# A change to a kernel

A Trainium2 kernel in Tile for eight cores. Each change is traced through the code before it is run; then its result is given, and at the end why.

## The inputs

From the reference program:

~~~python
D_MODEL = 2048
BATCH = 1
SEQ = 256
DEPTH = 2
HEAD_DIM = 128
N_Q_HEADS = 12
N_KV_HEADS = 4
GROUP = N_Q_HEADS // N_KV_HEADS
N_MEM_HEADS = 4
MEM_LEN = 256
WINDOW = 128
SW_BLOCK = 128
MOBA_BLOCK = 256
MOBA_TOPK = 3
MOBA_Q_CHUNK = 16
D_FF = 4 * D_MODEL
N_A_LAYERS = DEPTH // 2
N_B_LAYERS = DEPTH - N_A_LAYERS
ALPHA = (2 * DEPTH) ** 0.25
BETA = (8 * DEPTH) ** -0.25
LN_EPS = 1e-5
NEG_INF = -1e30
Q_W = N_Q_HEADS * HEAD_DIM
KV_W = N_KV_HEADS * HEAD_DIM
MQ_W = N_MEM_HEADS * HEAD_DIM
MIX_W = Q_W + MQ_W
IN_A_W = Q_W + 2 * KV_W + MQ_W
kernel_name = "yoco_swa_sink_moba_memory_deepnorm"
_drawn_inputs = setup_float32
def setup_float32(seed: int = 0) -> dict:
    key = jax.random.key(0)
    ks = jax.random.split(key, 12)
    nrm = jax.random.normal
    s = D_MODEL ** -0.5
    x = nrm(ks[0], (BATCH, SEQ, D_MODEL), jnp.float32)
    mem = nrm(ks[1], (BATCH, MEM_LEN, D_MODEL), jnp.float32)
    col_a = jnp.concatenate([jnp.ones((Q_W + KV_W,)), jnp.full((KV_W,), BETA),
                             jnp.ones((MQ_W,))]).astype(jnp.float32)
    w_in_a = nrm(ks[2], (N_A_LAYERS, D_MODEL, IN_A_W), jnp.float32) * s * col_a
    sinks_a = nrm(ks[3], (N_A_LAYERS, N_Q_HEADS), jnp.float32) * 0.5
    w_q_b = nrm(ks[4], (N_B_LAYERS, D_MODEL, MIX_W), jnp.float32) * s
    col_kv = jnp.concatenate([jnp.ones((KV_W,)), jnp.full((KV_W,), BETA)]).astype(jnp.float32)
    w_kv_shared = nrm(ks[5], (D_MODEL, 2 * KV_W), jnp.float32) * s * col_kv
    col_m = jnp.concatenate([jnp.ones((MQ_W,)), jnp.full((MQ_W,), BETA)]).astype(jnp.float32)
    w_mem_kv = nrm(ks[6], (DEPTH, D_MODEL, 2 * MQ_W), jnp.float32) * s * col_m
    w_o = nrm(ks[7], (DEPTH, MIX_W, D_MODEL), jnp.float32) * (MIX_W ** -0.5) * BETA
    w_up = nrm(ks[8], (DEPTH, D_MODEL, D_FF), jnp.float32) * s
    w_down = nrm(ks[9], (DEPTH, D_FF, D_MODEL), jnp.float32) * (D_FF ** -0.5) * BETA
    ln_g = 1.0 + 0.02 * nrm(ks[10], (DEPTH, 2, D_MODEL), jnp.float32)
    ln_b = 0.02 * nrm(ks[11], (DEPTH, 2, D_MODEL), jnp.float32)
    return {"x": x, "mem": mem, "w_in_a": w_in_a, "sinks_a": sinks_a, "w_q_b": w_q_b,
            "w_kv_shared": w_kv_shared, "w_mem_kv": w_mem_kv, "w_o": w_o,
            "w_up": w_up, "w_down": w_down, "ln_g": ln_g, "ln_b": ln_b}
def setup_float32(seed=0):
    import zlib
    import numpy as np
    out = dict(_drawn_inputs(seed))
    spreads = {}
    factors = {'mem': 4.319, 'sinks_a': 8.0, 'w_mem_kv': 3.655}
    for name, (base, spread) in spreads.items():
        noise = np.random.default_rng([zlib.crc32(name.encode()), seed]).standard_normal(out[name].shape)
        drawn = base * np.exp(spread * noise) if base else spread * noise
        out[name] = __import__('jax').numpy.asarray(drawn.astype(out[name].dtype))
    for name, factor in factors.items():
        out[name] = (out[name] * factor).astype(out[name].dtype)
    return out
def setup_inputs():
    return {k: jnp.asarray(v).astype(jnp.bfloat16) for k, v in setup_float32(0).items()}
~~~

## The kernel

This version passes the check below.

~~~python
import numpy as np
import ml_dtypes
import concourse.bass as bass
from concourse import mybir
BF = mybir.dt.bfloat16
F32 = mybir.dt.float32
ALU = mybir.AluOpType
ACTF = mybir.ActivationFunctionType
ALPHA = 4.0 ** 0.25
EPS = 1e-5
SCALE = 128.0 ** -0.5
GROUPS = [list(range(8))]
DEPTH_Q = 3
KORD = list(range(0, 16, 2)) + list(range(1, 16, 2))
def input_shard_spec():
    c = ("core_a", "core_b", "hbm")
    return {
        "mem": (None, None, c),
        "w_up": (None, None, c),
        "w_down": (None, c, None),
    }
def _tables():
    slopes = (2.0 ** (-8.0 * np.arange(1, 13) / 12.0)).astype(np.float32)
    per = np.zeros((8, 128, 6), np.float32)
    sel = np.zeros((8, 13, 2), np.float32)
    for r in range(8):
        p, par = r // 2, r % 2
        ha = 3 * p + 2 * par
        pair = [slopes[ha], np.float32(0.0) if par else slopes[3 * p + 1]]
        for i in range(2):
            hi = pair[i].astype(ml_dtypes.bfloat16).astype(np.float32)
            per[r, :, 2 * i] = -hi
            per[r, :, 2 * i + 1] = -(pair[i] - hi)
        per[r, :, 4] = 1.0 - par
        per[r, :, 5] = par
        sel[r, ha, 0] = -1.0
        sel[r, 12 if par else 3 * p + 1, 1] = -1.0
    q = np.arange(128)[:, None]
    k = np.arange(128)[None, :]
    neg = -1e33
    cur = np.where(q >= k, -(q - k), neg).astype(np.float32)
    prev_w = np.where(k > q, -(q + 128 - k), neg).astype(np.float32)
    prev_c = (-(q + 128 - k)).astype(np.float32)
    d0 = np.concatenate([cur, np.full((128, 128), neg)], 1)
    dw = np.concatenate([prev_w, cur], 1)
    dc = np.concatenate([prev_c, cur], 1)
    ident = np.eye(128)
    gsel = np.zeros((128, 128))
    gsel[np.arange(128) // 16, np.arange(128)] = 1.0
    cb = np.concatenate([ident, gsel, d0, dw, dc], 1).astype(ml_dtypes.bfloat16)
    tok = np.arange(128) % 16
    bm = (tok[:, None] == tok[None, :]).astype(np.float32) / 2048.0
    return per, sel.astype(ml_dtypes.bfloat16), cb, bm
def kernel(tc, ins, outs):
    nc = tc.nc
    V, S, T, SP, G = nc.vector, nc.scalar, nc.tensor, nc.sync, nc.gpsimd
    per_np, sel_np, cb_np, bm_np = _tables()
    per_d = nc.inline_tensor(per_np, name="tab_per")
    sel_d = nc.inline_tensor(sel_np, name="tab_sel")
    cb_d = nc.inline_tensor(cb_np, name="tab_cb")
    bm_d = nc.inline_tensor(bm_np, name="tab_bm")
    pid = SP.partition_id()
    par = pid % 2
    pr = pid // 2
    prs = {"T": None, "S": None, "V": None}
    for e, eng in (("T", T), ("S", S), ("V", V)):
        prs[e] = eng.snap(eng.partition_id() // 2).with_bounds(min_val=0, max_val=3)
    ha = SP.snap(pid + pr + par).with_bounds(min_val=0, max_val=11)
    x = ins["x"]
    with (
        tc.sbuf_pool(name="w", bufs=1) as wp,
        tc.sbuf_pool(name="act", bufs=1) as ap,
        tc.sbuf_pool(name="wk", bufs=2) as wk,
        tc.psum_pool(name="ps", bufs=1) as ps,
    ):
        paced = []
        def dma(out, in_, cost=1):
            ins_ = SP.dma_start(out=out, in_=in_)
            paced.append(ins_)
            if len(paced) > DEPTH_Q:
                tc.add_manual_dep(
                    ins_.ins,
                    paced[-1 - DEPTH_Q].ins.name,
                    mybir.DependencyInfo(mybir.DependencyClass.Sync, mybir.DependencyReason.DATA),
                    reason="bound the queue ahead of exchanges",
                )
            return ins_
        def load(shape, dt, src, name, pool=ap):
            t = pool.tile(shape, dt, name=name)
            SP.dma_start(out=t[:], in_=src)
            return t
        memn = ap.tile([128, 2, 256], BF, name="memn")
        ident_t = ap.tile([128, 128], BF, name="ident")
        ident = ident_t[:]
        xn = [wk.tile([128, 2048], BF, name="y") for b in range(2)]
        def load_x(eng, b):
            for c in range(2):
                eng.dma_start(
                    out=xn[b][:, 1024 * c : 1024 * c + 1024],
                    in_=x[0, 128 * b : 128 * b + 128, 1024 * c : 1024 * c + 1024],
                )
        S.dma_start(out=ident, in_=cb_d[:, 0:128])
        S.dma_start(out=memn[:], in_=ins["mem"][0].rearrange("(h t) c -> t h c", t=128))
        load_x(S, 0)
        S.preload_act_table_set("natural_log_exp_and_others")
        def load_cols(tile_ap, src2d, off):
            for k in range(2):
                dma(
                    tile_ap[:, 8 * k : 8 * k + 8, :],
                    src2d[1024 * k : 1024 * k + 1024, bass.ds(off, 128)].rearrange("(k j) c -> j k c", j=128),
                )
        WA = ins["w_in_a"][0]
        QB = ins["w_q_b"][0]
        KVB = ins["w_kv_shared"]
        offb_a = SP.snap(128 * (3 * pr + 1) + par * (2560 - 128 - 256 * pr)).with_bounds(min_val=128, max_val=2944)
        offb_b = SP.snap(128 * (3 * pr + 1) + par * (1536 - 128 - 256 * pr)).with_bounds(min_val=128, max_val=1920)
        kvo = SP.snap(128 * pr + 512 * par).with_bounds(min_val=0, max_val=896)
        mo = SP.snap(128 * pr + 512 - 512 * par).with_bounds(min_val=0, max_val=896)
        wq, wkv, wm, wo = [], [], [], []
        wup, wdn = [], []
        def load_qkv(l):
            q_ = [wp.tile([128, 16, 128], BF, name=f"wq{l}{i}", tag=f"wq{i}") for i in range(2)]
            kv_ = wp.tile([128, 16, 128], BF, name=f"wkv{l}", tag="wkv")
            qs, ob = (WA, offb_a) if l == 0 else (QB, offb_b)
            load_cols(kv_, WA if l == 0 else KVB, kvo + 1536 if l == 0 else kvo)
            load_cols(q_[0], qs, 128 * ha)
            load_cols(q_[1], qs, ob)
            wq.append(q_)
            wkv.append(kv_)
        def load_mem(l):
            m_ = wp.tile([128, 16, 128], BF, name=f"wm{l}", tag="wm")
            load_cols(m_, ins["w_mem_kv"][l], mo)
            wm.append(m_)
        def load_wo(l):
            o_ = [wp.tile([128, 2048], BF, name=f"wo{l}{i}", tag=f"wo{i}") for i in range(2)]
            for i, off in enumerate((128 * ha, offb_b)):
                for c in range(2):
                    cs = slice(1024 * c, 1024 * c + 1024)
                    dma(o_[i][:, cs], ins["w_o"][l][bass.ds(off, 128), cs])
            wo.append(o_)
        def load_up(l):
            u_ = []
            for c in range(4):
                halves = []
                for hf in range(2):
                    t = wp.tile([128, 8, 256], BF, name=f"wu{l}{c}{hf}", tag=f"wu{c}{hf}")
                    for k in range(2):
                        r0 = 1024 * hf + 512 * k
                        dma(
                            t[:, 4 * k : 4 * k + 4, :],
                            ins["w_up"][l, r0 : r0 + 512, 256 * c : 256 * c + 256].rearrange("(k j) c -> j k c", j=128),
                        )
                    halves.append(t)
                u_.append(halves)
            wup.append(u_)
        def load_down(l):
            d_ = []
            for n in range(4):
                halves = []
                for hf in range(2):
                    t = wp.tile([128, 4, 512], BF, name=f"wd{l}{n}{hf}", tag=f"wd{n}{hf}")
                    for k in range(2):
                        r0 = 512 * hf + 256 * k
                        dma(
                            t[:, 2 * k : 2 * k + 2, :],
                            ins["w_down"][l, r0 : r0 + 256, 512 * n : 512 * n + 512].rearrange(
                                "(k j) c -> j k c", j=128
                            ),
                        )
                    halves.append(t)
                d_.append(halves)
            wdn.append(d_)
        load_mem(0)
        load_x(SP, 1)
        load_qkv(0)
        per = load([128, 6], F32, per_d[bass.ds(pid, 1), :, :].rearrange("o p c -> (o p) c"), "per")
        sel = load([13, 2], BF, sel_d[bass.ds(pid, 1), :, :].rearrange("o p c -> (o p) c"), "sel")
        sk = ap.tile([13, 1], BF, name="sk")
        G.memset(sk[:], -1e30)
        SP.dma_start(out=sk[0:12, :], in_=ins["sinks_a"].rearrange("o h -> h o"))
        cb = load([128, 896], BF, cb_d[:, 128:1024], "cb")
        gsel = cb[:, 0:128]
        dtab = [cb[:, 128 + 256 * i : 384 + 256 * i] for i in range(3)]
        load_wo(0)
        xtok = x[0].rearrange("t (f n) -> t f n", n=256)
        hown = [
            load([128, 256], BF, xtok[bass.ds(16 * pid + 128 * b, 16), :, :].rearrange("t f n -> f t n"), f"hx{b}")
            for b in range(2)
        ]
        bm = load([128, 128], F32, bm_d[:, :], "bm")
        gb_in = ap.tile([8, 4, 2, 256], BF, name="gb_in")
        SP.dma_start(out=gb_in[:, :, 0, :], in_=ins["ln_g"].rearrange("l i (f n) -> f (l i) n", n=256))
        SP.dma_start(out=gb_in[:, :, 1, :], in_=ins["ln_b"].rearrange("l i (f n) -> f (l i) n", n=256))
        load_up(0)
        load_down(0)
        load_mem(1)
        load_qkv(1)
        load_wo(1)
        load_up(1)
        load_down(1)
        def bank(tag, n, shape, dt=F32):
            return ps.tile(shape, dt, tag=tag, name=tag, bufs=n)
        ev, od = per[:, 4:5], per[:, 5:6]
        recv = [[ap.tile([128, 8, 256], BF, name=f"recv{i}{b}")[:] for b in range(2)] for i in range(2)]
        gath1 = ap.tile([128, 2, 2048], BF, name="gath1")
        gath0 = ap.tile([128, 2, 2048], BF, name="gath0")
        gath = [[g_[:, b, :] for b in range(2)] for g_ in (gath0, gath1)]
        xt = gath1[:].rearrange("p b (k t) -> p (b k) t", t=256)
        memt = ap.tile([128, 8, 2, 256], BF, name="memt")
        memt_f = memt[:].rearrange("p r c t -> p r (c t)")
        rmv = ap.tile([128, 8, 256], BF, name="rmv")
        rkv = [ap.tile([128, 8, 128], BF, name=f"rkv{b}") for b in range(2)]
        bufs = recv[0] + recv[1] + [gath0[:], gath1[:], memt[:], rmv[:], rkv[0][:], rkv[1][:]]
        with tc.collective(replica_groups=GROUPS, shared_outs=bufs, sems=30) as cc:
            sems = list(cc.sems)
            def gather(dst, src, how="R p e -> S p R e", sizes=None):
                s = sems.pop(0)
                inc = cc.remote_dma_broadcast_einops(dst, src, remote_sem=s, repeat=how, sizes=sizes)
                cc.wait_inc(s, inc, acquire=[dst])
            def scatter_chunk(dst, y, n, s):
                return cc.remote_dma_broadcast_einops(
                    dst[32 * n : 32 * n + 32],
                    y[:, 512 * n : 512 * n + 512],
                    remote_sem=s,
                    rearrange="R (S t) (f n) -> S (f t) R n",
                    sizes=dict(t=16, f=2),
                )
            ev_t = {}
            clock = [0.0]
            def sig(name, delay=0.0):
                ev_t[name] = clock[0] + delay
            def run(streams):
                live = [[g, 0.0, None, 0] for g in streams]
                while live:
                    best = None
                    for n, st in enumerate(live):
                        at = st[1]
                        if st[2] is not None:
                            if st[2] not in ev_t:
                                continue
                            at = max(at, ev_t[st[2]])
                        key = (max(at, clock[0]), st[3], n)
                        if best is None or key < best[0]:
                            best = (key, st)
                    (at, _, _), st = best
                    clock[0] = at
                    try:
                        cost, delay, wait, low = next(st[0])
                    except StopIteration:
                        live.remove(st)
                        continue
                    clock[0] += cost
                    st[1:] = [clock[0] + delay, wait, low]
            locked, locked_a = [False], [False]
            def take():
                while locked[0]:
                    yield go(0, 0.1)
                locked[0] = True
            def go(cost=0.0, delay=0.0, wait=None, low=0):
                return cost, delay, wait, low
            slo = ap.tile([128, 2, 2, 128], BF, name="slo")
            def slopes_in():
                for i in range(2):
                    for j in range(2):
                        V.tensor_scalar(slo[:, i, j, :], ident, per[:, 2 * i + j : 2 * i + j + 1], None, ALU.mult)
            def gains_in():
                for i in range(4):
                    pg = bank("m", 2, [128, 512])
                    T.matmul(
                        pg[:], lhsT=gsel[0:8, :], rhs=gb_in[:, i].rearrange("p a n -> p (a n)"), start=True, stop=True
                    )
                    S.copy(gb[:, i].rearrange("p a n -> p (a n)"), pg[:])
            gb = ap.tile([128, 4, 2, 256], BF, name="gb")
            mt = ap.tile([128, 2, 256], BF, name="mt")
            ktb = [ap.tile([128, 2, 128], F32, name=f"ktb{l}") for l in range(2)]
            vb = [ap.tile([128, 2, 128], BF, name=f"vb{l}") for l in range(2)]
            kta = [ap.tile([128, 2, 128], BF, name=f"kta{l}") for l in range(2)]
            va = [ap.tile([128, 2, 128], BF, name=f"va{l}") for l in range(2)]
            for l in range(2):
                G.memset(kta[l][:, 1, :], 0.0)
                G.memset(va[l][:, 1, :], 0.0)
            def x_transpose(b, q):
                pt = bank("acc", 2, [128, 4, 128], BF)
                for i in range(4):
                    kb = 4 * q + i
                    T.transpose(pt[:, i, :], xn[b][:, 128 * kb : 128 * kb + 128], ident)
                dst = xt[:, 4 * q : 4 * q + 4, 128 * b : 128 * b + 128]
                if q % 2:
                    S.copy(dst, pt[:])
                else:
                    V.tensor_copy(dst, pt[:])
            def mem_transpose():
                for c in range(2):
                    pt = bank("m", 2, [128, 2, 128], BF)
                    for h in range(2):
                        T.transpose(pt[:, h, :], memn[:, h, 128 * c : 128 * c + 128], ident)
                    S.copy(mt[:, c, :], pt[:].rearrange("p h t -> p (h t)"))
                gather(memt_f, mt[:].rearrange("p c t -> p (c t)"))
            def ht_view(ap_):
                v = ap_.rearrange("p (c r f t) -> p c f r t", c=2, f=8, r=8)
                return lambda kb: v[:, kb % 2, kb // 2]
            def pick(eng, t, i):
                return t[:, bass.ds(2 * prs[eng] + i, 1), :].rearrange("p o t -> p (o t)")
            def mem_kv(l):
                pk = bank("m", 2, [128, 512])
                for kb in KORD:
                    T.matmul(
                        pk[:, 0:256],
                        lhsT=wm[l][:, kb, :],
                        rhs=memt[:, kb // 2, kb % 2, :],
                        start=kb == KORD[0],
                        stop=kb == KORD[-1],
                    )
                    if kb in (6, 14, 7, 15):
                        yield go(0.5)
                mk = wk.tile([128, 256], BF, name="mk", bufs=1)
                S.copy(mk[:], pk[:, 0:256])
                gather(rmv[:], mk[:])
                V.tensor_scalar(ktb[l][:].rearrange("p h t -> p (h t)"), pk[:, 0:256], od, None, ALU.mult)
            def mem_v(l):
                pv = bank("m", 2, [128, 2, 128], BF)
                for h in range(2):
                    T.transpose(pv[:, h, :], pick("T", rmv, 0)[:, 128 * h : 128 * h + 128], ident)
                V.tensor_scalar(vb[l][:], pv[:], od, None, ALU.mult)
                sig(f"mem{l}", 0.5)
            def kv_proj(l, ht, n):
                pk = bank("m", 2, [128, 512])
                for kb in KORD:
                    T.matmul(pk[:, 0:n], lhsT=wkv[l][:, kb, :], rhs=ht(kb), start=kb == KORD[0], stop=kb == KORD[-1])
                kv = wk.tile([128, 256], BF, name="kv", bufs=1)
                S.copy(kv[:, 0:n], pk[:, 0:n])
                return kv
            def q_proj(l, ht, n, i):
                pq = bank("up", 2, [128, 512])
                for kb in KORD:
                    T.matmul(pq[:, 0:n], lhsT=wq[l][i][:, kb, :], rhs=ht(kb), start=kb == KORD[0], stop=kb == KORD[-1])
                q = wk.tile([128, 256], F32 if i else BF, name=f"q{i}")
                S.activation(q[:, 0:n], pq[:, 0:n], ACTF.Copy, scale=-SCALE)
                return q
            def kv_in(l, b):
                pv = bank("m", 2, [128, 128], BF)
                T.transpose(pv[:], pick("T", rkv[b], 1), ident)
                S.copy(kta[l][:, b, :], pick("S", rkv[b], 0))
                V.scalar_tensor_tensor(ktb[l][:, b, :], pick("V", rkv[b], 0), ev, ktb[l][:, b, :], ALU.mult, ALU.add)
                S.copy(va[l][:, b, :], pv[:])
                V.scalar_tensor_tensor(vb[l][:, b, :], pv[:], ev, vb[l][:, b, :], ALU.mult, ALU.add)
            def bias(l, b):
                tab = dtab[0] if b == 0 else dtab[1 + l]
                pls = []
                for i in range(2):
                    pl = bank("lg", 2, [128, 512])
                    for j in range(2):
                        T.matmul(pl[:, 0:256], lhsT=slo[:, i, j, :], rhs=tab, start=j == 0, stop=False)
                    if l == 0:
                        T.matmul(
                            pl[:, 256:257],
                            lhsT=sk[:].to_broadcast([13, 128]),
                            rhs=sel[:, i : i + 1],
                            start=False,
                            stop=False,
                        )
                    pls.append(pl)
                return pls
            def attn(l, b, qt, q0, pls):
                n = 257 if l == 0 else 256
                while locked_a[0]:
                    yield go(0, 0.1)
                locked_a[0] = True
                if pls is None:
                    pls = bias(l, b)
                kt, vv = (kta[l], ktb[l]), (va[l], vb[l])
                nm = wk.tile([128, 2], F32, name="nm")
                den = wk.tile([128, 2], F32, name="den")
                pe = wk.tile([128, 2, 257], F32, name="pe")
                pn = wk.tile([128, 2, 256], BF, name="pn")
                for i in range(2):
                    T.matmul(
                        pls[i][:, 0:256],
                        lhsT=qt[i][:, q0 : q0 + 128],
                        rhs=kt[i][:].rearrange("p h t -> p (h t)"),
                        start=False,
                        stop=True,
                    )
                for i in range(2):
                    V.tensor_reduce(nm[:, i : i + 1], pls[i][:, 0:n], axis=mybir.AxisListType.X, op=ALU.min)
                    S.activation(
                        pe[:, i, 0:n],
                        pls[i][:, 0:n],
                        ACTF.Exp,
                        bias=nm[:, i : i + 1],
                        scale=-1.0,
                        accum_out=den[:, i : i + 1],
                    )
                for i in range(2):
                    V.reciprocal(den[:, i : i + 1], den[:, i : i + 1])
                    V.tensor_scalar(pn[:, i, :], pe[:, i, 0:256], den[:, i : i + 1], None, ALU.mult)
                yield go(1.1 if l == 0 else 0.7, 2.9)
                locked_a[0] = False
                pt = bank("m", 2, [128, 4, 128], BF)
                pts = wk.tile([128, 4, 128], BF, name="pts")
                for i in range(2):
                    for h in range(2):
                        T.transpose(pt[:, 2 * i + h, :], pn[:, i, 128 * h : 128 * h + 128], ident)
                    if i:
                        V.tensor_copy(pts[:, 2:4, :], pt[:, 2:4, :])
                    else:
                        S.copy(pts[:, 0:2, :], pt[:, 0:2, :])
                yield go(0.4, 0.7)
                at = wk.tile([128, 2, 128], BF, name="at")
                po = bank("m", 2, [128, 2, 128])
                for i in range(2):
                    for h in range(2):
                        T.matmul(po[:, i, :], lhsT=vv[i][:, h, :], rhs=pts[:, 2 * i + h, :], start=h == 0, stop=h == 1)
                S.copy(at[:], po[:])
                yield go(0.4, 0.7)
                return at
            def rows_out(s, b, mm, cost, low):
                y = wk.tile([128, 2048], BF, name="y")
                rv = recv[s % 2][b]
                sem = sems.pop(0)
                inc = 0
                for n in range(4):
                    yp = bank("acc", 2, [128, 512])
                    mm(n, yp)
                    dst = y[:, 512 * n : 512 * n + 512]
                    S.copy(dst, yp[:])
                    inc += scatter_chunk(rv, y, n, sem)
                    yield go(cost, 0, None, low)
                cc.wait_inc(sem, inc, acquire=[rv])
                sig(f"y{s}{b}")
            def out_proj(l, b, at):
                def mm(n, yp):
                    for i in range(2):
                        T.matmul(
                            yp[:],
                            lhsT=at[:, i, :],
                            rhs=wo[l][i][:, 512 * n : 512 * n + 512],
                            start=i == 0,
                            stop=i == 1,
                        )
                yield from rows_out(2 * l, b, mm, 0.6 if l else 0.95, 0)
            def up(l, ht):
                ut = wk.tile([128, 8, 128], BF, name="ut")
                for g in range(2):
                    pu = bank("up", 2, [128, 4, 128])
                    for i in range(4):
                        m = 4 * g + i
                        for kb in KORD:
                            T.matmul(
                                pu[:, i, :],
                                lhsT=wup[l][m // 2][kb // 8][:, kb % 8, 128 * (m % 2) : 128 * (m % 2) + 128],
                                rhs=ht(kb),
                                start=kb == KORD[0],
                                stop=kb == KORD[-1],
                            )
                        if i < 3:
                            yield go(1.05, 0, None, 1)
                    r = wk.tile([128, 4, 128], F32, name="r")
                    for c in range(2):
                        S.activation(r[:, 2 * c : 2 * c + 2], pu[:, 2 * c : 2 * c + 2], ACTF.Relu)
                    for c in range(2):
                        S.activation(ut[:, 4 * g + 2 * c : 4 * g + 2 * c + 2, :], r[:, 2 * c : 2 * c + 2], ACTF.Square)
                    yield go(1.05, 0, None, 1)
                return ut
            def down(l, b, ut):
                def mm(n, yp):
                    for k in range(8):
                        T.matmul(
                            yp[:],
                            lhsT=ut[:, k, :],
                            rhs=wdn[l][n][k // 4][:, k % 4, :],
                            start=k == 0,
                            stop=k == 7,
                        )
                yield from rows_out(2 * l + 1, b, mm, 2.1, 1)
            def norm(s, b):
                rv = recv[s % 2][b]
                yield go(0, 2.3)
                yield from take()
                t1 = wk.tile([128, 4, 256], BF, name="t1")
                V.tensor_tensor(t1[:], rv[:, 0:4, :], rv[:, 4:8, :], ALU.add)
                t2 = wk.tile([128, 2, 256], BF, name="t2")
                V.tensor_tensor(t2[:], t1[:, 0:2, :], t1[:, 2:4, :], ALU.add)
                t3 = wk.tile([128, 256], F32, name="t3")
                V.tensor_tensor(t3[:], t2[:, 0, :], t2[:, 1, :], ALU.add)
                z = wk.tile([128, 256], F32, name="z")
                st = wk.tile([128, 2], F32, name="st")
                V.scalar_tensor_tensor(z[:], hown[b][:], ALPHA, t3[:], ALU.mult, ALU.add, accum_out=st[:, 0:1])
                sq = wk.tile([128, 256], F32, name="sq")
                V.scalar_tensor_tensor(sq[:], z[:], 1.0, z[:], ALU.mult, ALU.mult, accum_out=st[:, 1:2])
                yield go(0, 2.7)
                pst = bank("m", 2, [128, 512])
                T.matmul(pst[:, 0:2], lhsT=bm[:], rhs=st[:], start=True, stop=True)
                mv = wk.tile([128, 2], F32, name="mv")
                mean = wk.tile([128, 2], F32, name="mean")
                V.tensor_copy(mean[:], pst[:, 0:2])
                V.scalar_tensor_tensor(mv[:, 0:1], mean[:, 0:1], mean[:, 0:1], mean[:, 1:2], ALU.mult, ALU.subtract)
                V.tensor_scalar(mv[:, 0:1], mv[:, 0:1], 0.0, EPS, ALU.min, ALU.subtract)
                S.activation(mv[:, 1:2], mv[:, 0:1], ACTF.Ln, scale=-1.0)
                S.activation(mv[:, 1:2], mv[:, 1:2], ACTF.Exp, scale=-0.5)
                zg = wk.tile([128, 256], F32, name="zg")
                V.scalar_tensor_tensor(zg[:], z[:], mean[:, 0:1], gb[:, s, 0, :], ALU.subtract, ALU.mult)
                h = ap.tile([128, 256], BF, name=f"h{s}{b}", tag=f"h{b}")
                V.scalar_tensor_tensor(h[:], zg[:], mv[:, 1:2], gb[:, s, 1, :], ALU.mult, ALU.add)
                gt = gath[s % 2][b]
                if s == 3:
                    locked[0] = False
                    gv = gt.rearrange("p (r n) -> p r n", r=8)
                    gather(gv, h[:], "R (f t) e -> S (t f) R e", dict(f=8, t=16))
                    yield go(0, 2.0)
                    o_ = outs[0][0, 128 * b : 128 * b + 128, :].rearrange("(r t) (f n) -> (t f) r n", r=8, f=8)
                    for c in range(2):
                        (SP if c else S).dma_start(out=o_[:, 4 * c : 4 * c + 4], in_=gv[:, 4 * c : 4 * c + 4])
                    return None
                yield go(0, 2.3)
                hs = wk.tile([128, 2, 128], BF, name="hs")
                gc = gt.rearrange("p (c r n) -> p c r n", c=2, r=8)
                for c in range(2):
                    pt = bank("m", 2, [128, 128], BF)
                    T.transpose(pt[:], h[:, 128 * c : 128 * c + 128], ident)
                    V.tensor_copy(hs[:, c, :], pt[:])
                    gather(gc[:, c], hs[:, c, :])
                locked[0] = False
                hf = ap.tile([128, 256], F32, name=f"hf{s}{b}", tag=f"hf{b}")
                V.scalar_tensor_tensor(hf[:], zg[:], mv[:, 1:2], gb[:, s, 1, :], ALU.mult, ALU.add)
                hown[b] = hf
                sig(f"h{s}{b}", 2.6)
                yield go(0.1, 2.6)
                return ht_view(gt)
            qt0, pls0 = [], []
            def start():
                yield go(0, 3.0)
                mem_transpose()
                for b in range(2):
                    for q in range(4):
                        x_transpose(b, q)
                yield go(10.0, 0)
                yield from mem_kv(0)
                sig("mv0", 1.5)
                xr = lambda kb: xt[:, kb, :]
                kv = kv_proj(0, xr, 256)
                for b in range(2):
                    gather(rkv[b][:], kv[:, 128 * b : 128 * b + 128])
                yield go(4.0)
                slopes_in()
                qt0.append(q_proj(0, xr, 256, 0))
                yield go(4.0)
                mem_v(0)
                qt0.append(q_proj(0, xr, 256, 1))
                pls0.append(bias(0, 0))
                yield go(3.0)
                for b in range(2):
                    kv_in(0, b)
                    sig(f"q{b}", 1.0)
                    yield go(0.2)
                yield go(0, 0, "y00")
                gains_in()
                yield go(1.0)
            def later_mem():
                yield go(0, 0, "y10")
                yield from mem_kv(1)
                yield go(0, 3.0)
                mem_v(1)
            def block(b):
                yield go(0, 0, f"q{b}")
                pls = pls0[0] if b == 0 else None
                at = yield from attn(0, b, qt0, 128 * b, pls)
                yield from out_proj(0, b, at)
                ht = yield from norm(0, b)
                ut = yield from up(0, ht)
                yield go(0, 1.0, None, 1)
                yield from down(0, b, ut)
                ht = yield from norm(1, b)
                kv = kv_proj(1, ht, 128)
                gather(rkv[b][:], kv[:, 0:128])
                yield go(1.0)
                qt = []
                for i in range(2):
                    qt.append(q_proj(1, ht, 128, i))
                    yield go(1.0)
                pls = None
                yield go(0.0, 0.6, "mem1")
                kv_in(1, b)
                yield go(0.1, 0.7)
                at = yield from attn(1, b, qt, 0, pls)
                yield from out_proj(1, b, at)
                ht = yield from norm(2, b)
                ut = yield from up(1, ht)
                yield go(0, 1.0, None, 1)
                yield from down(1, b, ut)
                yield from norm(3, b)
            E = mybir.EngineType
            with tc.manual_schedule(engines={E.PE, E.Pool, E.DVE}):
                run([start(), block(0), block(1), later_mem()])
~~~

## The check

Each version is built for the chip and then run in the instruction-level simulator with its race detector on. The run must end, and the outputs must be finite and agree with the reference within bounds. A version can fail by a data race, a semaphore race, a deadlock, NaN or inf, wrong values, a read of memory that it has not written, or a refusal by the build. The simulator fills memory that was never written with NaN and refuses most reads of bytes that still belong to an earlier tile. Tile gives a tile its slot at its first write; tiles of one tag take their slots in the order in which the code first writes them, while other ready work may be reordered; a deadlock over slots is found when the kernel is built.

## Change 1, to the kernel above

~~~diff
--- before.py
+++ after.py
@@ -16,6 +16,7 @@
     c = ("core_a", "core_b", "hbm")
     return {
         "mem": (None, None, c),
+        "w_mem_kv": (None, None, ("hbm", "core_a", "core_b")),
         "w_up": (None, None, c),
         "w_down": (None, c, None),
     }
@@ -25,16 +26,16 @@
     sel = np.zeros((8, 13, 2), np.float32)
     for r in range(8):
         p, par = r // 2, r % 2
-        ha = 3 * p + 2 * par
-        pair = [slopes[ha], np.float32(0.0) if par else slopes[3 * p + 1]]
+        ha = 3 * p + par
+        pair = [slopes[ha], slopes[3 * p + 2] if par else np.float32(0.0)]
         for i in range(2):
             hi = pair[i].astype(ml_dtypes.bfloat16).astype(np.float32)
             per[r, :, 2 * i] = -hi
             per[r, :, 2 * i + 1] = -(pair[i] - hi)
-        per[r, :, 4] = 1.0 - par
-        per[r, :, 5] = par
+        per[r, :, 4] = par
+        per[r, :, 5] = 1.0 - par
         sel[r, ha, 0] = -1.0
-        sel[r, 12 if par else 3 * p + 1, 1] = -1.0
+        sel[r, 3 * p + 2 if par else 12, 1] = -1.0
     q = np.arange(128)[:, None]
     k = np.arange(128)[None, :]
     neg = -1e33
@@ -65,7 +66,7 @@
     prs = {"T": None, "S": None, "V": None}
     for e, eng in (("T", T), ("S", S), ("V", V)):
         prs[e] = eng.snap(eng.partition_id() // 2).with_bounds(min_val=0, max_val=3)
-    ha = SP.snap(pid + pr + par).with_bounds(min_val=0, max_val=11)
+    ha = SP.snap(3 * pr + par).with_bounds(min_val=0, max_val=11)
     x = ins["x"]
     with (
         tc.sbuf_pool(name="w", bufs=1) as wp,
@@ -89,7 +90,7 @@
             t = pool.tile(shape, dt, name=name)
             SP.dma_start(out=t[:], in_=src)
             return t
-        memn = ap.tile([128, 2, 256], BF, name="memn")
+        memn = ap.tile([128, 2, 256], BF, name="memn", tag="hx_m")
         ident_t = ap.tile([128, 128], BF, name="ident")
         ident = ident_t[:]
         xn = [wk.tile([128, 2048], BF, name="y") for b in range(2)]
@@ -102,6 +103,7 @@
         S.dma_start(out=ident, in_=cb_d[:, 0:128])
         S.dma_start(out=memn[:], in_=ins["mem"][0].rearrange("(h t) c -> t h c", t=128))
         load_x(S, 0)
+        load_x(S, 1)
         S.preload_act_table_set("natural_log_exp_and_others")
         def load_cols(tile_ap, src2d, off):
             for k in range(2):
@@ -112,24 +114,29 @@
         WA = ins["w_in_a"][0]
         QB = ins["w_q_b"][0]
         KVB = ins["w_kv_shared"]
-        offb_a = SP.snap(128 * (3 * pr + 1) + par * (2560 - 128 - 256 * pr)).with_bounds(min_val=128, max_val=2944)
-        offb_b = SP.snap(128 * (3 * pr + 1) + par * (1536 - 128 - 256 * pr)).with_bounds(min_val=128, max_val=1920)
+        offb_a = SP.snap(2560 + 128 * pr - par * (2304 - 256 * pr)).with_bounds(min_val=256, max_val=2944)
+        offb_b = SP.snap(1536 + 128 * pr - par * (1280 - 256 * pr)).with_bounds(min_val=256, max_val=1920)
         kvo = SP.snap(128 * pr + 512 * par).with_bounds(min_val=0, max_val=896)
-        mo = SP.snap(128 * pr + 512 - 512 * par).with_bounds(min_val=0, max_val=896)
         wq, wkv, wm, wo = [], [], [], []
         wup, wdn = [], []
-        def load_qkv(l):
-            q_ = [wp.tile([128, 16, 128], BF, name=f"wq{l}{i}", tag=f"wq{i}") for i in range(2)]
+        def load_kv(l):
             kv_ = wp.tile([128, 16, 128], BF, name=f"wkv{l}", tag="wkv")
+            load_cols(kv_, WA if l == 0 else KVB, kvo + 1536 if l == 0 else kvo)
+            wkv.append(kv_)
+        def load_q(l, i):
+            q_ = wp.tile([128, 16, 128], BF, name=f"wq{l}{i}", tag=f"wq{i}")
             qs, ob = (WA, offb_a) if l == 0 else (QB, offb_b)
-            load_cols(kv_, WA if l == 0 else KVB, kvo + 1536 if l == 0 else kvo)
-            load_cols(q_[0], qs, 128 * ha)
-            load_cols(q_[1], qs, ob)
-            wq.append(q_)
-            wkv.append(kv_)
+            load_cols(q_, qs, ob if i else 128 * ha)
+            if i == 0:
+                wq.append([])
+            wq[l].append(q_)
         def load_mem(l):
-            m_ = wp.tile([128, 16, 128], BF, name=f"wm{l}", tag="wm")
-            load_cols(m_, ins["w_mem_kv"][l], mo)
+            m_ = wp.tile([128, 16, 128], BF, name=f"wm{l}")
+            for k in range(2):
+                dma(
+                    m_[:, 8 * k : 8 * k + 8, :],
+                    ins["w_mem_kv"][l].rearrange("(j k) c -> j k c", k=16)[:, 8 * k : 8 * k + 8, :],
+                )
             wm.append(m_)
         def load_wo(l):
             o_ = [wp.tile([128, 2048], BF, name=f"wo{l}{i}", tag=f"wo{i}") for i in range(2)]
@@ -170,9 +177,9 @@
                     halves.append(t)
                 d_.append(halves)
             wdn.append(d_)
+        load_kv(0)
         load_mem(0)
-        load_x(SP, 1)
-        load_qkv(0)
+        load_q(0, 0)
         per = load([128, 6], F32, per_d[bass.ds(pid, 1), :, :].rearrange("o p c -> (o p) c"), "per")
         sel = load([13, 2], BF, sel_d[bass.ds(pid, 1), :, :].rearrange("o p c -> (o p) c"), "sel")
         sk = ap.tile([13, 1], BF, name="sk")
@@ -181,20 +188,24 @@
         cb = load([128, 896], BF, cb_d[:, 128:1024], "cb")
         gsel = cb[:, 0:128]
         dtab = [cb[:, 128 + 256 * i : 384 + 256 * i] for i in range(3)]
+        load_q(0, 1)
         load_wo(0)
+        load_mem(1)
         xtok = x[0].rearrange("t (f n) -> t f n", n=256)
         hown = [
             load([128, 256], BF, xtok[bass.ds(16 * pid + 128 * b, 16), :, :].rearrange("t f n -> f t n"), f"hx{b}")
             for b in range(2)
         ]
         bm = load([128, 128], F32, bm_d[:, :], "bm")
-        gb_in = ap.tile([8, 4, 2, 256], BF, name="gb_in")
+        gb_t = wp.tile([128, 4, 512], BF, name="gb_in", tag="wd31")
+        gb_in = gb_t[0:8].rearrange("f i (a n) -> f i a n", a=2)
         SP.dma_start(out=gb_in[:, :, 0, :], in_=ins["ln_g"].rearrange("l i (f n) -> f (l i) n", n=256))
         SP.dma_start(out=gb_in[:, :, 1, :], in_=ins["ln_b"].rearrange("l i (f n) -> f (l i) n", n=256))
         load_up(0)
         load_down(0)
-        load_mem(1)
-        load_qkv(1)
+        load_kv(1)
+        load_q(1, 0)
+        load_q(1, 1)
         load_wo(1)
         load_up(1)
         load_down(1)
@@ -206,11 +217,12 @@
         gath0 = ap.tile([128, 2, 2048], BF, name="gath0")
         gath = [[g_[:, b, :] for b in range(2)] for g_ in (gath0, gath1)]
         xt = gath1[:].rearrange("p b (k t) -> p (b k) t", t=256)
-        memt = ap.tile([128, 8, 2, 256], BF, name="memt")
-        memt_f = memt[:].rearrange("p r c t -> p r (c t)")
-        rmv = ap.tile([128, 8, 256], BF, name="rmv")
+        memt = ap.tile([128, 16, 256], BF, name="memt")
+        rmv = [ap.tile([128, 8, 256], BF, name=f"rmv{l}") for l in range(2)]
+        warm = ap.tile([128, 512], BF, name="warm")
+        G.memset(warm[:], 0.0)
         rkv = [ap.tile([128, 8, 128], BF, name=f"rkv{b}") for b in range(2)]
-        bufs = recv[0] + recv[1] + [gath0[:], gath1[:], memt[:], rmv[:], rkv[0][:], rkv[1][:]]
+        bufs = recv[0] + recv[1] + [gath0[:], gath1[:], memt[:], rmv[0][:], rmv[1][:], rkv[0][:], rkv[1][:]]
         with tc.collective(replica_groups=GROUPS, shared_outs=bufs, sems=30) as cc:
             sems = list(cc.sems)
             def gather(dst, src, how="R p e -> S p R e", sizes=None):
@@ -229,6 +241,10 @@
             clock = [0.0]
             def sig(name, delay=0.0):
                 ev_t[name] = clock[0] + delay
+            def keep_warm(gap):
+                bk = bank("acc", 2, [128, 512])
+                for _ in range(int(gap / 0.28)):
+                    T.matmul(bk[:], lhsT=warm[:, 0:128], rhs=warm[:], start=True, stop=True)
             def run(streams):
                 live = [[g, 0.0, None, 0] for g in streams]
                 while live:
@@ -243,6 +259,8 @@
                         if best is None or key < best[0]:
                             best = (key, st)
                     (at, _, _), st = best
+                    if at - clock[0] > 0.6:
+                        keep_warm(at - clock[0] - 0.4)
                     clock[0] = at
                     try:
                         cost, delay, wait, low = next(st[0])
@@ -267,7 +285,7 @@
                 for i in range(4):
                     pg = bank("m", 2, [128, 512])
                     T.matmul(
-                        pg[:], lhsT=gsel[0:8, :], rhs=gb_in[:, i].rearrange("p a n -> p (a n)"), start=True, stop=True
+                        pg[:], lhsT=gsel[0:8, :], rhs=gb_t[0:8, i, :], start=True, stop=True
                     )
                     S.copy(gb[:, i].rearrange("p a n -> p (a n)"), pg[:])
             gb = ap.tile([128, 4, 2, 256], BF, name="gb")
@@ -290,12 +308,13 @@
                 else:
                     V.tensor_copy(dst, pt[:])
             def mem_transpose():
+                dst = memt[:].rearrange("p (kk c) t -> p kk c t", c=2)
                 for c in range(2):
                     pt = bank("m", 2, [128, 2, 128], BF)
                     for h in range(2):
-                        T.transpose(pt[:, h, :], memn[:, h, 128 * c : 128 * c + 128], ident)
+                        T.transpose(pt[:, h, :], memn[:, h, c::2], ident)
                     S.copy(mt[:, c, :], pt[:].rearrange("p h t -> p (h t)"))
-                gather(memt_f, mt[:].rearrange("p c t -> p (c t)"))
+                    gather(dst[:, :, c, :], mt[:, c, :], "R (jj kk) t -> S (R jj) kk t", dict(jj=16, kk=8))
             def ht_view(ap_):
                 v = ap_.rearrange("p (c r f t) -> p c f r t", c=2, f=8, r=8)
                 return lambda kb: v[:, kb % 2, kb // 2]
@@ -307,7 +326,7 @@
                     T.matmul(
                         pk[:, 0:256],
                         lhsT=wm[l][:, kb, :],
-                        rhs=memt[:, kb // 2, kb % 2, :],
+                        rhs=memt[:, kb, :],
                         start=kb == KORD[0],
                         stop=kb == KORD[-1],
                     )
@@ -315,12 +334,12 @@
                         yield go(0.5)
                 mk = wk.tile([128, 256], BF, name="mk", bufs=1)
                 S.copy(mk[:], pk[:, 0:256])
-                gather(rmv[:], mk[:])
+                gather(rmv[l][:], mk[:])
                 V.tensor_scalar(ktb[l][:].rearrange("p h t -> p (h t)"), pk[:, 0:256], od, None, ALU.mult)
             def mem_v(l):
                 pv = bank("m", 2, [128, 2, 128], BF)
                 for h in range(2):
-                    T.transpose(pv[:, h, :], pick("T", rmv, 0)[:, 128 * h : 128 * h + 128], ident)
+                    T.transpose(pv[:, h, :], pick("T", rmv[l], 1)[:, 128 * h : 128 * h + 128], ident)
                 V.tensor_scalar(vb[l][:], pv[:], od, None, ALU.mult)
                 sig(f"mem{l}", 0.5)
             def kv_proj(l, ht, n):
@@ -348,7 +367,7 @@
                 tab = dtab[0] if b == 0 else dtab[1 + l]
                 pls = []
                 for i in range(2):
-                    pl = bank("lg", 2, [128, 512])
+                    pl = bank("up" if l == 0 and b else "lg", 2, [128, 512])
                     for j in range(2):
                         T.matmul(pl[:, 0:256], lhsT=slo[:, i, j, :], rhs=tab, start=j == 0, stop=False)
                     if l == 0:
@@ -363,10 +382,10 @@
                 return pls
             def attn(l, b, qt, q0, pls):
                 n = 257 if l == 0 else 256
-                while locked_a[0]:
-                    yield go(0, 0.1)
-                locked_a[0] = True
-                if pls is None:
+                if l:
+                    while locked_a[0]:
+                        yield go(0, 0.1)
+                    locked_a[0] = True
                     pls = bias(l, b)
                 kt, vv = (kta[l], ktb[l]), (va[l], vb[l])
                 nm = wk.tile([128, 2], F32, name="nm")
@@ -395,7 +414,8 @@
                     V.reciprocal(den[:, i : i + 1], den[:, i : i + 1])
                     V.tensor_scalar(pn[:, i, :], pe[:, i, 0:256], den[:, i : i + 1], None, ALU.mult)
                 yield go(1.1 if l == 0 else 0.7, 2.9)
-                locked_a[0] = False
+                if l:
+                    locked_a[0] = False
                 pt = bank("m", 2, [128, 4, 128], BF)
                 pts = wk.tile([128, 4, 128], BF, name="pts")
                 for i in range(2):
@@ -486,7 +506,7 @@
                 z = wk.tile([128, 256], F32, name="z")
                 st = wk.tile([128, 2], F32, name="st")
                 V.scalar_tensor_tensor(z[:], hown[b][:], ALPHA, t3[:], ALU.mult, ALU.add, accum_out=st[:, 0:1])
-                sq = wk.tile([128, 256], F32, name="sq")
+                sq = wk.tile([128, 256], F32, name="sq", bufs=1)
                 V.scalar_tensor_tensor(sq[:], z[:], 1.0, z[:], ALU.mult, ALU.mult, accum_out=st[:, 1:2])
                 yield go(0, 2.7)
                 pst = bank("m", 2, [128, 512])
@@ -529,41 +549,44 @@
                 return ht_view(gt)
             qt0, pls0 = [], []
             def start():
-                yield go(0, 3.0)
+                yield go(0, 2.6)
                 mem_transpose()
+                yield go(0.5)
                 for b in range(2):
                     for q in range(4):
                         x_transpose(b, q)
-                yield go(10.0, 0)
-                yield from mem_kv(0)
-                sig("mv0", 1.5)
+                    yield go(1.2, 1.0)
                 xr = lambda kb: xt[:, kb, :]
+                yield go(0, 2.0)
                 kv = kv_proj(0, xr, 256)
                 for b in range(2):
                     gather(rkv[b][:], kv[:, 128 * b : 128 * b + 128])
-                yield go(4.0)
+                yield go(2.4, 2.0)
+                yield from mem_kv(0)
+                yield go(0, 2.0)
+                qt0.append(q_proj(0, xr, 256, 0))
                 slopes_in()
-                qt0.append(q_proj(0, xr, 256, 0))
-                yield go(4.0)
+                yield go(2.2)
                 mem_v(0)
+                for b in range(2):
+                    pls0.append(bias(0, b))
+                    kv_in(0, b)
+                    yield go(0.9)
                 qt0.append(q_proj(0, xr, 256, 1))
-                pls0.append(bias(0, 0))
-                yield go(3.0)
+                yield go(2.2, 0.5)
                 for b in range(2):
-                    kv_in(0, b)
-                    sig(f"q{b}", 1.0)
-                    yield go(0.2)
+                    sig(f"q{b}", 0.0)
                 yield go(0, 0, "y00")
                 gains_in()
                 yield go(1.0)
             def later_mem():
-                yield go(0, 0, "y10")
+                yield go(0, 0.2, "y00")
                 yield from mem_kv(1)
                 yield go(0, 3.0)
                 mem_v(1)
             def block(b):
                 yield go(0, 0, f"q{b}")
-                pls = pls0[0] if b == 0 else None
+                pls = pls0[b]
                 at = yield from attn(0, b, qt0, 128 * b, pls)
                 yield from out_proj(0, b, at)
                 ht = yield from norm(0, b)
~~~

### Trace

1. Hunks in order.
   - Shard spec: `w_mem_kv` is now sharded over its columns, ordered `("hbm", "core_a", "core_b")`.
   - `_tables`: `ha`, `pair`, per columns 4 and 5, and `sel` swap the parity roles.
   - `ha` register: `3 * pr + par`.
   - `memn` gets tag `hx_m`.
   - `load_x(S, 1)` moves to the S queue.
   - `offb_a` and `offb_b` are rewritten and `mo` is dropped. `load_kv` and `load_q` are split out, and `load_mem` reads its shard into untagged `wm{l}`.
   - The load order changes. `gb_in` becomes a view of `gb_t`, under tag `wd31`.
   - `memt` is [128,16,256], there are two `rmv` tiles, and `warm` is added.
   - `keep_warm` adds matmuls into tag `acc`.
   - `gains_in` reads `gb_t`. `mem_transpose` reads with stride 2 and gathers twice.
   - `mem_kv` and `mem_v` use `rmv[l]`, index 1.
   - `bias` takes tag `up` when `l == 0 and b`.
   - `attn` locks only for `l = 1`. `sq` has bufs=1.
   - `start` is reordered, `later_mem` waits on `y00`, and `block` uses `pls0[b]`.

2. Heads. Core r=0: ha=0, second slot is memory, sel row 12. Core r=1: ha=1, second head 2. Core r=7: ha=10, second head 11. `offb_b` for par=1 is 1536+128pr-1280+256pr = 256+384pr, which is 128(3pr+2). At pr=3 that is 1408, inside its bounds. `offb_a` gives the same for par=1, and 2560+128pr (2944 at most) for par=0. Together with `sel[r, 3 * p + 2 if par else 12, 1]` every head appears once.

3. Does the memory shard match the roles? With hbm as the major axis, and the core number's low bit being hbm (as `par` uses it), core pid holds columns 128(4par+pr). Even cores hold memory keys and odd cores memory values. `od` is now 1 on even cores, where `ktb` takes the local `pk`. The values come from the odd core through `pick("T", rmv[l], 1)`, index 2pr+1. `ev` = par adds the ordinary K and V on odd cores. This agrees.

4. Does the memory contraction order agree? Weight `(j k) c -> j k c` with k=16 puts row 16j+kb at partition j. Core R holds mem columns 256R+16jj+2kk+c. `memn[:, h, c::2]` has 128 columns, and partition i=8jj+kk holds local column 2i+c. The gather sends it to partition 16R+jj, index kk of `dst[:, :, c, :]`, so kb=2kk+c. The feature is 16(16R+jj)+2kk+c, the same on both sides.

5. Semaphores: `sems=30`. Pops are mem_transpose 2, `mem_kv` 2, rkv 4, `rows_out` 8, norms 0 to 2 twelve (two per norm over two blocks), and norm 3 two. The sum is exactly 30, so the list does not run out.

6. SBUF space, per partition, in bytes.
   - wp: wq 8192, wkv 4096, wm 8192, wo 8192, wu 32768, wd 32768 (`gb_t` shares `wd31`); total 94208.
   - ap: memn, ident, cb, hx, bm and small tiles about 4704; recv 16384; gath 16384; memt 8192; rmv 8192; warm 1024; rkv 4096; slo 1024; gb 4096; mt 1024; ktb 2048; vb, kta and va 3072; h 1024; hf 2048; total about 73312.
   - wk: y 8192, mk and kv 1024, q 3072, nm and den 128, pe 4160, pn 2048, pts 2048, at 1024, ut 4096, r 4096, t1 4096, t2, t3 and z 6144, st, mv and mean 192, sq 1024, zg 2048, hs 1024; total about 44416.
   - The sum is about 211936. The Trainium skill's SBUF page gives about 208 KiB usable, which is 212992. It fits by about 1 KiB, so no refusal follows from this sum.

7. `gb_t` on `wd31`: the tile written by `load_down(0)` for n=3, hf=1 waits until `gains_in` has read `gb_t`. `gains_in` runs after `y00`, which needs `wo` of layer 0, loaded earlier. The first `down` comes after norm 0, which reads `gb` itself. No cycle shows here.

8. `keep_warm`: `warm` is written by `G.memset` before the matmuls. Its bank has tag `acc`, is written by PE alone and has no reader, so it releases. `x_transpose` and `rows_out` read their `acc` tiles before yielding. This closes.

9. PSUM tags: m 2, acc 2, lg 2, up 2, which is all 8 banks. `bias` now has `bank("up" if l == 0 and b else "lg", 2, ...)`. So `bias(0, 1)` takes two `up` tiles, returned as `pls0[1]` and held until block 1's `attn`. Which other `up` tiles are written around them? In `start`, in code order:
   - tile A: `q_proj(0, xr, 256, 0)`, read by `S.activation`, then free;
   - loop b=0: `bias(0, 0)` takes both `lg` slots;
   - loop b=1: `bias(0, 1)` writes tile B (i=0) and tile C (i=1), both `up`. C takes A's slot after A's activation;
   - then `qt0.append(q_proj(0, xr, 256, 1))` asks for tile D, also `up`, with bufs=2.

10. Can D obtain a slot? B and C occupy both. B is released only after its last accessor: in `attn(0, 1, ...)` that is the QK matmul into `pls[0]`, then `V.tensor_reduce` and the `Exp` activation. C likewise, and its matmul also needs `qt[1]`, which D produces. So C depends on D directly.

11. Could B be freed early, since its matmul needs only `qt[0]`, `kta[0]` and the bias? All exist before D. But that matmul is a PE instruction issued by block 1, which resumes only at `sig(f"q{b}", 0.0)`, after `q_proj(0, xr, 256, 1)` has been traced. The run is under `tc.manual_schedule(engines={E.PE, E.Pool, E.DVE})`, so PE keeps the traced order: D's 16 matmuls stand before it. D's first matmul waits for B's release, and that release waits for a PE matmul behind D. The cycle is closed.

12. Is it avoided by the order of the blocks? `block(0)` uses only `lg` for `pls0[0]` and touches `up` first in `up(0, ht)`, much later. No traced instruction before D reads B or C. Before the change `bias(0, 0)` held `lg` only, and block 1 made its bias inside `attn`, so `up` was free for both projections. The cycle is new with this change.

13. Remaining places: layer 0's `attn` without the lock reads separate banks (`lg` for b=0, `up` for b=1). `later_mem` now overlaps earlier work, but `wm1` and `rmv[1]` are separate tiles. `sq` with bufs=1 has no later reader of its data. Nothing there fails first.

14. Weighing: numerics, semaphore count and space close. The `up` tag needs three live tiles with two slots, in a fixed PE order, on every schedule. The forecast is a deadlock over slots, found when the kernel is built.

Verdict before the run: it deadlocks (chance of passing: 4 in 100).

### Result

The version deadlocked.

~~~text
concourse.bass_interp.DeadlockException: Deadlock detected!
Tile wd031_209 (needed by I-210, InstDMACopy from kernel.py::79) is waiting for a slot of tag 'wd31' of pool 'w' (bufs=1); all of that tag's slots are held by gb_in_161.
Tile up_500 (needed by I-501, InstMatmult from kernel.py::355) is waiting for a slot of tag 'up' (without tag= or offset=, a tile's tag is its name) of pool 'ps' (bufs=2); all of that tag's slots are held by up_486, up_490.
If the tiles on a line above must be live at the same time, raise bufs= for their tag or give some of them another tag.
Core 0, ins I-214, InstDMACopy from kernel.py::79 deadlocked waiting for instruction I-210, InstDMACopy from kernel.py::79 to complete in instruction I-214
Core 0, ins I-216, InstDMACopy from kernel.py::79 deadlocked waiting for instruction I-211, InstDMACopy from kernel.py::79 to complete in instruction I-216
Core 0, ins I-223, InstDMACopy from kernel.py::79 deadlocked waiting for instruction I-220, InstDMACopy from kernels/tile_own_23fff
~~~

## Trying a fix

Steps 9 to 11 found it: `up_486` and `up_490` are `bias(0, 1)`'s tiles, and `up_500`, needed by I-501, is the second projection's. `wd031_209` waits only because `gains_in`, reader of `gb_in_161`, stands behind them. The message is cut. Projecting first keeps both early biases.

~~~diff
--- before.py
+++ after.py
@@ -569,10 +569,10 @@
                 yield go(2.2)
                 mem_v(0)
+                qt0.append(q_proj(0, xr, 256, 1))
+                yield go(2.2, 0.5)
                 for b in range(2):
                     pls0.append(bias(0, b))
                     kv_in(0, b)
                     yield go(0.9)
-                qt0.append(q_proj(0, xr, 256, 1))
-                yield go(2.2, 0.5)
                 for b in range(2):
                     sig(f"q{b}", 0.0)
~~~

Both projection tiles are now freed by their `S.activation` before `bias(0, 1)` takes the two `up` slots. Block 1's `attn` releases those before block 0 reaches `up(0, ht)`, so PE order closes, and `gains_in` then frees `wd31`. The moved call needs only `xt` and `wq1`, and the 30 semaphores and the space total stay as they were. The remaining risk is a fault hidden until now: the strided memory gather or the new shard order. Chance of passing: 85 in 100.

The patched version passed the check.

The run confirms that the slot cycle is gone and that `wd31` drains once PE moves on; the hunk was the only one tried, and the version was not run on a chip. The strided memory gather and the shard order named as risks also pass. The patch cures the fault and keeps both early biases. It gives up issuing the biases and `kv_in` ahead of the second projection. No other printed place needs mending.

## Why change 1 failed

The message gives the deciding rule: a tile waits while all slots of its tag are held. Under `manual_schedule` PE keeps the traced order, so a slot whose release needs a later PE instruction cannot be freed for an earlier one. Before the change `bias` used `lg` for both layers, and block 1 called it inside `attn`, so each `up` tile of `start()` was freed by its own activation.

On a chip. The build stops while the instructions are being ordered, so no program exists and nothing reaches a chip.

The trace in hindsight. The forecast was right. Steps 9 to 11 decided it. Recounted: 30 semaphores, 211936 bytes, heads and `offb_b` offsets all agree.

Step 7 found no cycle in `wd31`. The message lists that tag, but only as a consequence of the PE stall; the patched version keeps `gb_t` on `wd31` and passes.

Step 3 rested on unprinted shard order ("the core number's low bit being hbm"). The pass of the patched version settles it under the simulator, along with steps 4, 6 and 8, whose lines the patch leaves untouched.

To carry over. When a tile that outlives its function is moved to another PSUM tag, list that tag's first writes in PE's fixed order and count, at each one, the tiles that still have an access to come. If the release of every slot waits on a PE instruction traced after the new tile's first write, the build stops.
